# A change to a kernel

A Trainium2 kernel in raw Bass. Each change is traced through the code before it is run; then its result is given, and at the end why.

## The inputs

From the reference program:

~~~python
D_MODEL = 1024
BATCH = 1
SEQ = 1024
DEPTH = 1
HEAD_DIM = 64
QBLK = 128
RMS_EPS = 1e-6
NEG = -1e30
FORCE = 1e30
A_HEADS = 4
A_QK = HEAD_DIM // 2
A_V = HEAD_DIM
B_HEADS = 4
B_KV = 2
B_WINDOW = 128
C_HEADS = 8
C_KV = 2
CMP_LEN = 32
CMP_STRIDE = 16
CMP_HID = 128
SLC_LEN = 64
SLC_TOPN = 8
SLC_QBLK = 64
C_WINDOW = 512
A_W = A_HEADS * A_V
B_W = B_HEADS * HEAD_DIM
C_W = C_HEADS * HEAD_DIM
D_MIX = A_W + B_W + C_W
KV_B = B_KV * HEAD_DIM
KV_C = C_KV * HEAD_DIM
N_GATES = 3 * C_HEADS
SPLIT_SIZES = (A_W, A_W, A_W, A_W, B_W, KV_B, KV_B, B_W, C_W, KV_C, KV_C, KV_C, KV_C, KV_C, KV_C, N_GATES, C_W)
IN_COLS = 4 * A_W + 2 * B_W + 2 * KV_B + 2 * C_W + 6 * KV_C + N_GATES
kernel_name = 'hybrid_diffattn_swa_nsa_parallel_heads'
_drawn_inputs = setup_inputs
def setup_inputs(seed: int = 0) -> dict:
    key = jax.random.key(seed)
    ks = jax.random.split(key, 17)
    f32 = jnp.float32
    nrm = lambda k, shape, sc: jax.random.normal(k, shape, dtype=f32) * sc
    return {
        'x': nrm(ks[0], (BATCH, SEQ, D_MODEL), 1.0),
        'norm_w': 1.0 + nrm(ks[1], (DEPTH, D_MODEL), 0.02),
        'w_in': nrm(ks[2], (DEPTH, D_MODEL, IN_COLS), D_MODEL ** -0.5),
        'w_out': nrm(ks[3], (DEPTH, D_MIX, D_MODEL), D_MIX ** -0.5),
        'diff_lq1': nrm(ks[4], (DEPTH, A_QK), 0.1),
        'diff_lk1': nrm(ks[5], (DEPTH, A_QK), 0.1),
        'diff_lq2': nrm(ks[6], (DEPTH, A_QK), 0.1),
        'diff_lk2': nrm(ks[7], (DEPTH, A_QK), 0.1),
        'diff_subln': 1.0 + nrm(ks[8], (DEPTH, A_V), 0.02),
        'sinks': nrm(ks[9], (DEPTH, B_HEADS), 1.0),
        'cmp_pe_k': nrm(ks[10], (DEPTH, CMP_LEN, HEAD_DIM), 0.1),
        'cmp_pe_v': nrm(ks[11], (DEPTH, CMP_LEN, HEAD_DIM), 0.1),
        'cmp_wk1': nrm(ks[12], (DEPTH, CMP_LEN * HEAD_DIM, CMP_HID), (CMP_LEN * HEAD_DIM) ** -0.5),
        'cmp_wk2': nrm(ks[13], (DEPTH, CMP_HID, HEAD_DIM), CMP_HID ** -0.5),
        'cmp_wv1': nrm(ks[14], (DEPTH, CMP_LEN * HEAD_DIM, CMP_HID), (CMP_LEN * HEAD_DIM) ** -0.5),
        'cmp_wv2': nrm(ks[15], (DEPTH, CMP_HID, HEAD_DIM), CMP_HID ** -0.5),
        'final_norm': 1.0 + nrm(ks[16], (D_MODEL,), 0.02),
    }
def setup_inputs(seed=0):
    import zlib
    import numpy as np
    out = dict(_drawn_inputs(seed))
    spreads = {}
    factors = {'norm_w': 4.959,
     'diff_lq1': 4.69,
     'diff_lk1': 5.856,
     'diff_lq2': 8.0,
     'diff_lk2': 8.0,
     'diff_subln': 8.0,
     'sinks': 8.0,
     'cmp_pe_k': 8.0,
     'cmp_pe_v': 4.816,
     'cmp_wk1': 3.094,
     'cmp_wk2': 3.08,
     'final_norm': 2.86}
    for name, (base, spread) in spreads.items():
        noise = np.random.default_rng([zlib.crc32(name.encode()), seed]).standard_normal(out[name].shape)
        drawn = base * np.exp(spread * noise) if base else spread * noise
        out[name] = jnp.asarray(drawn.astype(out[name].dtype))
    for name, factor in factors.items():
        out[name] = (out[name] * factor).astype(out[name].dtype)
    return out
~~~

## The kernel

This version passes the check below. Parts that the changes do not touch are left out, as marked.

~~~python
from contextlib import ExitStack
import numpy as np
import concourse.bass as bass
from concourse import mybir
F32 = mybir.dt.float32
F32R = mybir.dt.float32r
F16 = mybir.dt.float16
BF16 = mybir.dt.bfloat16
I32 = mybir.dt.int32
ALU = mybir.AluOpType
ACT = mybir.ActivationFunctionType
AX = mybir.AxisListType
P = 128
D = 1024
S = 1024
KT = D // P
NT = S // P
HD = 64
# ... lines 19 to 23 left out
PSCALE = 2.0 ** 14
A_H, B_H, C_H, KV = 4, 4, 8, 2
RC = C_H // KV
LAM_INIT = 0.2
QT_ORDER = (7, 3, 6, 2, 5, 1, 4, 0)
CW = 640
BW = 256
NCMP = 63
SEL_T = 4
# ... lines 33 to 35 left out
KWKC, VC, QA, KA, QB, KBKS, QC, GATE = 0, 2, (3, 5), (4, 6), 7, 9, 11, 15
CHUNKS = 23
FIRST_OF = {"start": 0, "diff": 7, "swa": 16, "cmp": 18}
# ... lines 39 to 53 left out
    def link(self, ins):
        ins.then_inc(self.sem, 1)
        self.n += 1
        self.eng.wait_ge(self.sem, self.start + self.n)
# ... lines 58 to 62 left out
class FillSignals:
    def __init__(self, nc, ctx):
        def sem(name):
            return ctx.enter_context(nc.semaphore(name))
# ... lines 67 to 71 left out
class Seams:
    def __init__(self, nc, ctx):
        def sem(name):
            return ctx.enter_context(nc.semaphore(name))
# ... lines 76 to 82 left out
        self.n_scored, self.n_valued, self.n_headed = sem("n_scored"), sem("n_valued"), sem("n_headed")
        self.n_added, self.n_a_pool, self.w_loaded = sem("n_added"), sem("n_a_squared_then_normed"), sem("w_out_loaded")
class Filler:
    def __init__(self, nc, sig, ring, w_feat, xh, xl, banks, first, last, feat_dram, gate_dram):
        self.nc, self.ring, self.w, self.xh, self.xl, self.banks = nc, ring, w_feat, xh, xl, banks
        self.first, self.last, self.feat, self.gate = first, last, feat_dram, gate_dram
        self.halves = 2 * (last - first)
        self.sig, self.loads, self.splits, self.before, self.tanhs = sig, sig.loads, sig.splits, sig.halves, sig.tanhs
# ... lines 91 to 129 left out
        bank = self.banks[u % len(self.banks)]
# ... lines 131 to 142 left out
    def copy_out(self, act, u, scale=1.0):
# ... lines 144 to 147 left out
    def gate_tanh(self, act, u):
        act.wait_ge(self.sig.done, self.before + u + 1)
        act.wait_ge(self.sig.stored[u % 2], self.stores + 16 * (u // 2))
        self.nc.scalar.activation(self.ring.stage[:, u % 2, :], self.banks[u % len(self.banks)][:, :], ACT.Tanh,
                                  scale=0.5).then_inc(self.sig.tanh, 1)
# ... lines 153 to 168 left out
def start_phase(nc, sig, x, x_turned, norm_col, identity, w_val_a, w_val_b, w_feat, feat_dram, w1, w2k, w2v, pe_pairs, ident, xh, xl,
# ... lines 170 to 181 left out
    LAST = FIRST_OF["diff"]
# ... lines 183 to 187 left out
    with ExitStack() as ctx:
        def sb(name, shape):
            return ctx.enter_context(nc.sbuf_tensor(name, shape, F32))
        def sem(name):
            return ctx.enter_context(nc.semaphore(name))
# ... lines 193 to 206 left out
        tp = [ctx.enter_context(nc.psum_tensor(f"features{i}", [P, 512], F32)) for i in range(4)]
# ... lines 208 to 234 left out
        def turned(i):
# ... lines 236 to 326 left out
        def _(act):
# ... lines 328 to 368 left out
            def first_part(s, i):
# ... lines 370 to 372 left out
                for v, at, out in value_parts(s, i, 0):
                    nc.scalar.activation(out, by_head(nat[q % 4], at, out.shape[1]), ACT.Copy,
                                         scale=rv[:, i, v:v + 1]).then_inc(v_first, 1)
# ... lines 376 to 380 left out
            def evacuate_high(c):
                if c == SPLIT[0]:
                    act.wait_ge(consts_in, 16 * 9)
                for h in range(2):
                    act.wait_ge(f_done, 2 * c + h + 1)
                    act.wait_ge(f_out[h], 16 * c)
                    nc.scalar.activation(ring.stage[:, h, :].bitcast(F32R), tp[(2 * c + h) % 4][:, :], ACT.Copy,
                                         scale=qsc[:, 4 + QA.index(c):5 + QA.index(c)] if c in QA else 1.0).then_inc(part_high, 1)
# ... lines 389 to 452 left out
        def _(dve):
# ... lines 454 to 495 left out
            def evacuate_low(c):
                for h, copied in ((0, left), (1, right)):
# ... lines 498 to 500 left out
                    scale = qsc[:, 4 + QA.index(c):5 + QA.index(c)] if c in QA else 1.0
# ... lines 502 to 700 left out
def softmax_chunks(tiles_of_unit):
    runs = [chunks_of(t) for t in tiles_of_unit]
    before = [0]
    for r in runs:
        before.append(before[-1] + len(r))
    return runs, before
def transpose_run(pe, nc, dst, src, run, first, ident):
    for j, kt in enumerate(run):
        c = (kt - first) * P
        mm = nc.tensor.transpose(dst[:, j, :], src[:, c:c + P], ident[:, :])
    return mm
def values_run(nc, out, ph, pl, run, v_of_tile, opens, closes, parts=2):
    for j, kt in enumerate(run):
        v = v_of_tile(kt)
        for part in range(parts):
            nc.tensor.matmul(out, ph[:, j, :], v[:, part, :], start=(opens and j == 0 and part == 0), stop=False)
        for part in range(parts - 1):
            mm = nc.tensor.matmul(out, pl[:, j, :], v[:, part, :], start=False,
                                  stop=(closes and j == len(run) - 1 and part == parts - 2))
    return mm
# ... lines 721 to 727 left out
class SwaHead:
    LOADS = 1 + B_H // KV
    def __init__(self, nc, ctx, seam, stacks, tile, feat_dram):
# ... lines 731 to 736 left out
        self.high_made, self.ready = ctx.enter_context(nc.semaphore("b_stack_high")), seam.b_stack_ready
# ... lines 738 to 753 left out
    def high(self, act, j):
# ... lines 755 to 758 left out
        else:
            h = B_H // KV * c + i - 1
            self.nc.scalar.activation(self.qs[:, h, :], self.raw[:, i, :], ACT.Copy,
                                      scale=HD ** -0.5 / slope4(h)).then_inc(self.high_made, 1)
# ... lines 763 to 776 left out
def diff_phase(nc, sig, a_dram, feat_dram, gate_dram, w_feat, xh, xl, ring, stacks, va, ya, yr, ident, bias, bias_in, qsc,
               coef, a_stack_in, dist_swa, sinks, swa, seam, block):
    UN = A_H * NT
    tiles = [list(range(QT_ORDER[n % NT] + 1)) for n in range(UN)]
    runs, before = softmax_chunks(tiles)
    STACKED = 16 * 12
    PS, GS = 3, 4
    K = 3 * A_QK
    LEAD = 2
    with ExitStack() as ctx:
        def sb(name, shape, dt):
            return ctx.enter_context(nc.sbuf_tensor(name, shape, dt))
        def sem(name):
            return ctx.enter_context(nc.semaphore(name))
        qs, ks = stacks[0:K, 0:4, :], stacks[0:K, 4:8, :]
        pr = yr[:, 0:2 * PS, :]
        nmax = sb("a_negated_max", [P, 2 * PS], F32)
        sums = sb("a_sums", [P, 2 * PS], F32)
        pth = sb("a_probsT_high", [P, GS, 4, P], F16)
        ptl = sb("a_probsT_low", [P, GS, 4, P], F16)
# ... lines 797 to 799 left out
        tp = [ctx.enter_context(nc.psum_tensor(f"a_turned{i}", [P, 4, P], F32)) for i in range(2)]
        ov = ctx.enter_context(nc.psum_tensor("a_out", [P, 512], F32))
# ... lines 802 to 804 left out
        turned, t_high, t_low = sem("a_turned"), sem("a_turned_high"), sem("a_turned_low")
        valued, copied = seam.a_valued, seam.a_copied
# ... lines 807 to 842 left out
        def _(act):
# ... lines 844 to 849 left out
            def high_part(n):
                for r, run in enumerate(runs[n]):
# ... lines 852 to 856 left out
                    nc.scalar.activation(pth[:, g % GS, 0:k, :], tp[g % 2][:, 0:k, :], ACT.Copy,
                                         scale=PSCALE).then_inc(t_high, 1)
# ... lines 859 to 891 left out
        def _(dve):
            def add_bias(n, m):
# ... lines 894 to 902 left out
                nc.vector.tensor_tensor_reduce(out=pr[:, s, 0:w], in0=sc[m][:, at:at + w], in1=bias[:, S - w:S],
                                               scale=-slope4(h), scalar=BIG, op0=ALU.add, op1=ALU.min,
# ... lines 905 to 1002 left out
def swa_phase(nc, sig, feat_dram, gate_dram, w_feat, xh, xl, ring, stacks, vbs, vscale, yr, ident, lead, swa, seam, block):
    UN = B_H * NT
    RB = B_H // KV
    tiles = [list(range(max(n % NT - 1, 0), n % NT + 1)) for n in range(UN)]
    LOADS = swa.LOADS
    SS, TS, GS = 2, 2, 4
    HELD = lead.halves - 1
    yb = yr[:, 0:2, :].rearrange("p a n -> p (a n)").rearrange("p (t d) -> p t d", t=NT)
    with ExitStack() as ctx:
        def sb(name, shape, dt):
            return ctx.enter_context(nc.sbuf_tensor(name, shape, dt))
        def sem(name):
            return ctx.enter_context(nc.semaphore(name))
        qs, kh, kl, bias, nsink, sink = swa.qs, swa.kh, swa.kl, swa.bias, swa.nsink, swa.sink
        pr = sb("b_probs", [P, GS, BW], F32)
        pth = sb("b_probsT_high", [P, GS, 2, P], F16)
        ptl = sb("b_probsT_low", [P, GS, 2, P], F16)
# ... lines 1020 to 1023 left out
        tp = [ctx.enter_context(nc.psum_tensor(f"b_turned{i}", [P, 4, P], F32)) for i in range(TS)]
        ov = [ctx.enter_context(nc.psum_tensor(f"b_out{i}", [P, 512], F32)) for i in range(2)]
# ... lines 1026 to 1028 left out
        turned, t_high, t_low = sem("b_turned"), sem("b_turned_high"), sem("b_turned_low")
        valued, chain, headed = seam.b_valued, sem("b_chain"), seam.b_headed
# ... lines 1031 to 1056 left out
        def _(act):
# ... lines 1058 to 1066 left out
            def high_part(n):
# ... lines 1068 to 1071 left out
                nc.scalar.activation(pth[:, n % GS, 0:k, :], tp[n % TS][:, 0:k, :], ACT.Copy,
                                     scale=PSCALE).then_inc(t_high, 1)
# ... lines 1074 to 1088 left out
        def _(dve):
            ch = Chain(dve, chain)
            def add_bias(n):
# ... lines 1092 to 1096 left out
                nc.vector.tensor_tensor_reduce(out=pr[:, n % GS, 0:w], in0=sc[n % SS][:, 0:w], in1=bias[:, BW - w:BW],
                                               scale=-slope4(h), scalar=nsink[:, h:h + 1], op0=ALU.add, op1=ALU.min,
                                               accum_out=nmax[:, h, qt:qt + 1]).then_inc(biased, 1)
            def low_part(n):
                dve.wait_ge(t_high, n + 1)
                k = len(tiles[n])
                nc.vector.scalar_tensor_tensor(out=ptl[:, n % GS, 0:k, :], in0=tp[n % TS][:, 0:k, :], scalar=PSCALE,
                                               in1=pth[:, n % GS, 0:k, :], op0=ALU.mult,
                                               op1=ALU.subtract).then_inc(t_low, 1)
            def write_out(h):
# ... lines 1107 to 1111 left out
                dve.wait_ge(valued, NT * (h + 1))
                nc.vector.tensor_tensor(yb[:, :, HD * h:HD * (h + 1)],
                                        ov[h % 2][:, :].rearrange("p (q d) -> p q d", q=NT),
                                        s.unsqueeze(2).broadcast_to([P, NT, HD]), ALU.mult).then_inc(headed, 1)
# ... lines 1116 to 1137 left out
        def _(pe):
# ... lines 1139 to 1148 left out
            def turn(n):
                pe.wait_ge(exped, n + 1)
                if n >= TS:
                    pe.wait_ge(t_low, n + 1 - TS)
                transpose_run(pe, nc, tp[n % TS], pr[:, n % GS, :], tiles[n], tiles[n][0], ident).then_inc(turned, 1)
            def values(n):
                h, qt = n // NT, n % NT
                if qt == 0 and h >= 2:
                    pe.wait_ge(headed, h - 1)
                pe.wait_ge(t_low, n + 1)
                values_run(nc, ov[h % 2][:, HD * qt:HD * (qt + 1)], pth[:, n % GS], ptl[:, n % GS], tiles[n],
                           lambda kt: vbs[:, kt, h // RB, :, :], True, True).then_inc(valued, 1)
# ... lines 1161 to 1164 left out
            for n in range(UN):
                if n + 2 < UN:
                    scores(n + 2)
                if n == NT:
                    pe.wait_ge(sig.copied, fill.before)
# ... lines 1170 to 1175 left out
def cmp_phase(nc, sig, feat_dram, gate_dram, w_feat, xh, xl, ring, stacks, yr, ident, kch, kcl, vc3, vscale, glog, unsel,
# ... lines 1177 to 1182 left out
    with ExitStack() as ctx:
        def sb(name, shape, dt):
            return ctx.enter_context(nc.sbuf_tensor(name, shape, dt))
        def sem(name):
            return ctx.enter_context(nc.semaphore(name))
        bc = sb("s_bias_cmp", [P, NT * HD], F32)
        cp = sb("s_cmp_probs", [P, 2, NT * HD], F32)
        pth = sb("s_cmpT_high", [P, 2, 4, P], F16)
        ptl = sb("s_cmpT_low", [P, 2, 4, P], F16)
# ... lines 1192 to 1201 left out
        tp = [ctx.enter_context(nc.psum_tensor(f"s_cmp_turned{i}", [P, 4, P], F32)) for i in range(2)]
        ov = [ctx.enter_context(nc.psum_tensor(f"s_cmp_out{i}", [P, 512], F32)) for i in range(2)]
# ... lines 1204 to 1238 left out
        def _(act):
            def stack(j):
                act.wait_ge(raw_in[j % 2], 32 * (j // 2 + 1))
                if j == C_H:
                    act.wait_ge(sig.done, fill.before + fill.halves - 2)
                dst = qs[:, j, :] if j < C_H else khw
                nc.scalar.copy(dst, raw[:, j % 2, :]).then_inc(stack_high, 1)
            def c_exponential(h):
                act.wait_ge(c_shifted, h + 1)
                nc.scalar.activation(cp[:, h % 2, :], cp[:, h % 2, :], ACT.Exp, scale=slope8(h)).then_inc(c_exped, 1)
            def c_high_part(h):
# ... lines 1250 to 1252 left out
                nc.scalar.activation(pth[:, h % 2, :, :], tp[h % 2][:, :, :], ACT.Copy, scale=PSCALE).then_inc(c_high, 1)
            nc.scalar.activation(gate[:, :, :], glog[:, :, :], ACT.Exp, scale=-1.0).then_inc(gate_exp, 1)
# ... lines 1255 to 1273 left out
        def _(dve):
# ... lines 1275 to 1279 left out
            def over_blocks(v):
                return v.unsqueeze(2).broadcast_to([P, NT, HD])
            def shift(h):
# ... lines 1283 to 1289 left out
                nc.vector.tensor_tensor(x, x, over_blocks(cmax[:, h, :]), ALU.subtract).then_inc(c_shifted, 1)
            def norm(h):
# ... lines 1292 to 1296 left out
                nc.vector.tensor_tensor(x, x, over_blocks(csum[:, h, :]), ALU.mult).then_inc(c_normed, 1)
                dve.wait_ge(c_normed, h + 1)
                late = cp[:, h % 2, SEL_T * HD:NT * HD]
# ... lines 1300 to 1304 left out
            def c_low_part(h):
                dve.wait_ge(c_high, h + 1)
                nc.vector.scalar_tensor_tensor(out=ptl[:, h % 2, :, :], in0=tp[h % 2][:, :, :], scalar=PSCALE,
                                               in1=pth[:, h % 2, :, :], op0=ALU.mult, op1=ALU.subtract).then_inc(c_low, 1)
# ... lines 1309 to 1337 left out
            for br in (1, 2):
                ch.link(nc.vector.tensor_scalar(by_branch[:, :, br:br + 1], by_branch[:, :, br:br + 1],
                                                vscale[:, 1, br:br + 1], None, ALU.mult))
# ... lines 1341 to 1344 left out
            for h in range(C_H):
                if h + 1 < C_H:
# ... lines 1347 to 1356 left out
            c_low_part(C_H - 1)
            choose(1)
            c_write_out(C_H - 2)
            fill.gate_out(dve, LEAD + C_H - 1)
            c_write_out(C_H - 1)
        @block.gpsimd
        def _(pool):
            def stack(j):
                pool.wait_ge(stack_high, j + 1)
                if j < C_H:
                    low = qs[HD:P, j, :]
                    nc.gpsimd.tensor_tensor(low, raw[HD:P, j % 2, :], low.bitcast(F32), ALU.subtract).then_inc(q_ready, 1)
                else:
                    nc.gpsimd.tensor_tensor(klw, raw[:, j % 2, :], khw.bitcast(F32), ALU.subtract).then_inc(q_ready, 1)
# ... lines 1371 to 1375 left out
            for h in range(C_H):
                if h + 3 < C_H + 1:
# ... lines 1378 to 1381 left out
        def _(pe):
# ... lines 1383 to 1393 left out
            def c_turn(h):
# ... lines 1395 to 1397 left out
                for p in range(PAIRS):
                    mm = nc.tensor.transpose(tp[h % 2][:, p, :], cp[:, h % 2, P * p:P * (p + 1)], ident[:, :])
                mm.then_inc(c_turned, 1)
            def c_values(h):
# ... lines 1402 to 1404 left out
                for half in range(2):
                    for p in range(PAIRS):
                        part = slice(HD * half, HD * (half + 1))
                        mm = values_run(nc, ov[half][:, HD * p:HD * (p + 1)], pth[part, h % 2, p:p + 1, :],
                                        ptl[part, h % 2, p:p + 1, :], [0], lambda _: vc3[part, h // RC, :, :], True, True, 3)
                mm.then_inc(c_valued, 1)
            pe.wait_ge(sig.copied, fill.before - 1)
            fill.project(pe, 0, range(KT))
            c_scores(0)
            pe.wait_ge(sig.copied, fill.before)
# ... lines 1415 to 1417 left out
            for h in range(C_H):
                if h + 2 < C_H:
# ... lines 1420 to 1425 left out
            c_values(C_H - 1)
def nsa_phase(nc, feat_dram, gate_dram, stacks, vbs, vw, ya, yr, ident, vscale, glog, unsel, keys_high, keys_low, raw, wl, gates,
              lam_size, w_out, bf, bw, win_in, subln, sig, seam, block):
    HU = 2 * NT
    UN = C_H * HU
    tiles = []
# ... lines 1432 to 1440 stand in the diff
    MASK_COLS = [(0, 640), (640, 1408), (1408, 2304), (2304, 3328)]
    LAST = UN // NT - 1
    SPLIT_AT = (GU + 9, GU + 25, 6 * HU + 5)
    STACK_AT = {1: 1, 2: GU - NT + 2, 3: GU + 2}
    SQUARES_AT, SUMS_AT, RSTD_AT, NORM_AT = (7, 13), (12, 20), 24, (25, 29)
    MASK_AT = {qt: (i + i // 2, GU - NT + QT_ORDER.index(qt) + 3) for i, qt in enumerate(MASKED)}
    yc = yr[:, 2:6, :].rearrange("p a n -> p (a n)").rearrange("p (t d) -> p t d", t=NT)
    qs, gate = stacks, glog
    with ExitStack() as ctx:
        def sb(name, shape, dt):
            return ctx.enter_context(nc.sbuf_tensor(name, shape, dt))
        def sem(name):
            return ctx.enter_context(nc.semaphore(name))
        kh = [keys_high[:, 1, :], keys_high[:, 0, :]]
        kl = [keys_low[:, 1, :], keys_low[:, 0, :]]
        sub = sb("n_subln", [P, HD], F32)
        arms = sb("n_a_rstd", [P, NT * A_H], F32)
# ... lines 1458 to 1473 stand in the diff
        w_loaded, w_high, w_low = seam.w_loaded, sem("w_out_high"), sem("w_out_low")
        a_pool, a_vector = seam.n_a_pool, sem("n_a_sums_then_rstd")
        scored, biased, exped = seam.n_scored, sem("n_biased"), sem("n_exped")
        turned, t_high, t_low = sem("n_turned"), sem("n_turned_high"), sem("n_turned_low")
        valued, chain, headed, added = seam.n_valued, sem("n_chain"), seam.n_headed, seam.n_added
        inverted, gated, weighted = sem("n_sums_inverted"), sem("n_sums_gated"), sem("n_weighted")
        STORED = 16 * sig.stores
        def place(n):
            return n // HU, n % HU // NT, QT_ORDER[n % NT]
        def y_of(h):
# ... lines 1484 to 1489 stand in the diff
        def _(sp):
            def load_stack(j):
                if j >= 3:
# ... lines 1493 to 1512 left out
        def _(act):
            def exponentials(n):
                w = len(tiles[n]) * P
                hb, qt = n // NT, QT_ORDER[n % NT]
                act.wait_ge(biased, n + 1)
# ... lines 1518 to 1546 stand in the diff
            def a_sums(half):
                dve.wait_ge(a_pool, half + 1)
                cut = slice(NT // 2 * A_H * half, NT // 2 * A_H * (half + 1))
                nc.vector.tensor_reduce(arms[:, cut], squares[:, :].rearrange("p (h d) -> p h d", d=HD), AX.X,
# ... lines 1551 to 1560 left out
            def add_bias(n):
                w = len(tiles[n]) * P
                at = score_layout(len(tiles[n]))[0]
                h, br, qt = place(n)
# ... lines 1565 to 1571 stand in the diff
                    dve.wait_ge(masked, SEL_T * (h // RC) + MASKED.index(qt) + 1)
                    b = mb[:, MASK_COLS[qt - SEL_T][0]:MASK_COLS[qt - SEL_T][1]]
                nc.vector.tensor_tensor_reduce(out=pr[:, n % PS, 0:w], in0=sc[n % 2][:, at:at + w], in1=b,
# ... lines 1575 to 1587 stand in the diff
                nc.vector.reciprocal(s, s).then_inc(inverted, 1)
            def write_last():
                h, br = LAST // 2, LAST % 2
                s, last, out = sums[:, LAST % 4, :], red[:, LAST % 2, :, :], y_of(h)
# ... lines 1592 to 1599 stand in the diff
            add_bias(1)
            ch.link(nc.vector.tensor_scalar(small[:, 0:1], lam_size[:, :], 1.0 / PSCALE, vscale[:, 1, 0:1], ALU.mult, ALU.mult))
            ch.link(nc.vector.tensor_tensor(small[:, 1:2], small[:, 0:1], small[:, 0:1], ALU.mult))
            ch.link(nc.vector.tensor_scalar(small[:, 1:2], small[:, 1:2], 1.0 / HD, None, ALU.mult))
            ch.link(nc.vector.tensor_scalar(small[:, 2:3], small[:, 0:1], 0.5 * (1.0 - LAM_INIT), None, ALU.mult))
            for n in range(UN):
                if n + AHEAD < UN:
# ... lines 1607 to 1614 left out
            invert_sums(LAST)
            write_last()
        @block.gpsimd
        def _(pool):
            by_head = ya[:, :, :].rearrange("p t (h d) -> p (t h) d", d=HD)
            def stack(j):
# ... lines 1621 to 1625 left out
                nc.gpsimd.tensor_tensor(kl[j % 2], raw[:, j % 2, :], kh[j % 2].bitcast(F32),
                                        ALU.subtract).then_inc(k_ready, 1)
# ... lines 1628 to 1652 left out
            def split(s):
# ... lines 1654 to 1658 left out
                nc.gpsimd.tensor_tensor(wl[:, 2 * s:2 * s + 2, :], raw[:, :, :], high.bitcast(F32),
                                        ALU.subtract).then_inc(w_low, 1)
            def weigh_and_add(hb):
                h, br = hb // 2, hb % 2
# ... lines 1663 to 1669 stand in the diff
                if hb >= 1:
                    pool.wait_ge(added, hb)
                nc.gpsimd.tensor_tensor(out, out, part, ALU.add).then_inc(added, 1)
            pool.wait_ge(sig.done, sig.halves)
            for n in range(UN):
# ... lines 1675 to 1693 left out
        def _(pe):
            def scores(n):
                h, br, qt = place(n)
                c = h // RC
                if n % GU in (0, NT):
                    if (c, br) != (0, 0):
                        pe.wait_ge(k_ready, 2 * c + br)
# ... lines 1701 to 1703 left out
                first = tiles[n][0]
                parts = [(sc[n % 2][:, at:at + w], slice(first * P + key, first * P + key + w))
                         for at, key, w in score_layout(max(len(tiles[n]), 2))[1]]
                for out, keys in parts:
                    nc.tensor.matmul(out, q, kh[br][:, keys], start=True, stop=False)
                    mm = nc.tensor.matmul(out, q, kl[br][:, keys], start=False, stop=True)
# ... lines 1710 to 1732 stand in the diff
            pe.wait_ge(seam.s_summed, C_H)
            pe.wait_ge(sig.copied, sig.halves)
            for n in range(UN):
                if n + AHEAD < UN:
                    scores(n + AHEAD)
                turn(n)
                if n >= 2:
                    values(n - 2)
            values(UN - 2)
# ... lines 1742 to 1748 stand in the diff
        def sb(name, shape, dt):
            return ctx.enter_context(nc.sbuf_tensor(name, shape, dt))
        def sem(name):
            return ctx.enter_context(nc.semaphore(name))
# ... lines 1753 to 1762 left out
        tp = [ctx.enter_context(nc.psum_tensor(f"o_turned{i}", [P, 4, P], F32)) for i in range(4)]
        acc = [ctx.enter_context(nc.psum_tensor(f"o_acc{i}", [P, 512], F32)) for i in range(4)]
# ... lines 1765 to 1769 left out
        turned, gated, high, low = sem("o_turned"), sem("o_gated"), sem("o_high"), sem("o_low")
        done, added, squares, normed = sem("o_done"), sem("o_added"), sem("o_squares_then_roots"), sem("o_normed")
        @block.sync
        def _(sp):
            def load_gates(i):
                sp.wait_ge(gated, 2 * (i + 1 - GS))
                sp.dma_start(gates[:, i % GS, :, :],
                             gate_dram[:, :, i * P:(i + 1) * P].rearrange("k p n -> p k n")).then_inc(g_in[i % GS], 16)
            def load_x(i):
# ... lines 1779 to 1785 stand in the diff
            for i in range(NT):
                if i + GS < NT:
                    load_gates(i + GS)
# ... lines 1789 to 1795 left out
        def _(act):
            def high_part(i):
                if i >= 2:
                    act.wait_ge(done, 2 * i - 2)
                for h in range(2):
                    act.wait_ge(gated, 2 * i + h + 1)
                    nc.scalar.copy(yh[:, i % 2, 4 * h:4 * h + 4, :], yg[:, i % 2, 4 * h:4 * h + 4, :]).then_inc(high, 1)
            def square(i):
# ... lines 1804 to 1809 left out
                nc.scalar.activation(rs[:, i:i + 1], ss[:, i:i + 1], ACT.Sqrt, scale=1.0 / D, bias=epsc[:, 0:1]).then_inc(squares, 1)
            act.wait_ge(seam.w_loaded, W_LOADED)
            act.wait_ge(seam.n_scored, 2 * C_H * NT)
            nc.scalar.copy(wh[:, KT - 2:KT, :], raw[:, :, :]).then_inc(w_high, 1)
# ... lines 1814 to 1819 left out
        def _(dve):
            sc = Chain(dve, chain)
            nc.vector.memset(epsc[:, :], EPS).then_inc(eps_set, 1)
            def gate(i):
                if i >= GS:
                    dve.wait_ge(g_in[i % GS], 16 * (i // GS))
                for h in range(2):
                    dve.wait_ge(turned, 2 * i + h + 1)
# ... lines 1828 to 1830 left out
                    nc.vector.tensor_tensor(yg[:, i % 2, ks, :], tp[(2 * i + h) % 4][:, :, :], gates[:, i % GS, ks, :],
                                            ALU.mult).then_inc(gated, 1)
            def low_part(i):
                for h in range(2):
                    dve.wait_ge(high, 2 * i + h + 1)
                    ks = slice(4 * h, 4 * h + 4)
                    nc.vector.tensor_tensor(yl[:, i % 2, ks, :], yg[:, i % 2, ks, :], yh[:, i % 2, ks, :].bitcast(F32),
                                            ALU.subtract).then_inc(low, 1)
# ... lines 1839 to 1846 left out
            def normalise(i):
                dve.wait_ge(squares, 2 * i + 2)
                sc.link(nc.vector.reciprocal(rs[:, i:i + 1], rs[:, i:i + 1]))
# ... lines 1850 to 1856 stand in the diff
            nc.vector.tensor_tensor(wl[:, KT - 2:KT, :], raw[:, :, :], wh[:, KT - 2:KT, :].bitcast(F32),
                                    ALU.subtract).then_inc(w_low, 1)
            dve.wait_ge(rows_in, 16)
# ... lines 1860 to 1865 left out
        def _(pool):
            pool.wait_ge(low, 2)
            for i in range(1, NT):
                for h in range(2):
                    pool.wait_ge(high, 2 * i + h + 1)
                    ks = slice(4 * h, 4 * h + 4)
                    nc.gpsimd.tensor_tensor(yl[:, i % 2, ks, :], yg[:, i % 2, ks, :], yh[:, i % 2, ks, :].bitcast(F32),
                                            ALU.subtract).then_inc(low, 1)
        @block.tensor
        def _(pe):
# ... lines 1876 to 1881 left out
            def turn(i):
                for h in range(2):
                    if i >= 2:
                        pe.wait_ge(gated, 2 * i + h - 3)
# ... lines 1886 to 1892 stand in the diff
                for h in range(2):
                    cols = slice(512 * h, 512 * h + 512)
                    pe.wait_ge(high, 1)
# ... lines 1896 to 1917 left out
            pe.wait_ge(seam.n_added, BRANCHES - 4)
# ... lines 1919 to 1928 left out
def decoder_trunk(nc, x, x_turned, norm_col, w_feat, w_val_a, w_val_b, w_out, lams, subln, sinks, pe_pairs, cmp_w1, cmp_w2k, cmp_w2v, final_row,
# ... lines 1930 to 1933 left out
    with ExitStack() as ctx:
        def sb(name, shape, dt, scope=ctx):
            return scope.enter_context(nc.sbuf_tensor(name, shape, dt))
        ident = sb("identity", [P, P], F32)
        glog = sb("gate_logits", [P, NT, 3 * C_H], F32)
# ... lines 1939 to 1945 left out
        seam = Seams(nc, ctx)
# ... lines 1947 to 1952 left out
        vbs = sb("values_b_and_selected", [P, NT, 2 * KV, 2, HD], F16)
        vw = sb("values_window", [P, NT, KV, 2, HD], F16)
# ... lines 1955 to 1958 left out
        with ExitStack() as projected:
# ... lines 1960 to 1965 left out
            with ExitStack() as first:
                va = sb("values_a", [P, NT, A_H, 2, HD], F16, first)
                qsc = sb("query_scale", [P, 6], F32, first)
                lam_in = sb("a_lam_vectors", [P, 4, A_QK], F32, first)
                lam = sb("a_lam", [P, 8], F32, first)
                a_stack_in = [first.enter_context(nc.semaphore(f"a_stacks_in{i}")) for i in range(2)]
                start_phase(nc, sig, x, x_turned, norm_col, identity, w_val_a, w_val_b, w_feat, feat_dram, cmp_w1, cmp_w2k, cmp_w2v,
                            pe_pairs, ident, xh, xl, ring, stacks, ya, yr, va, vbs, vw, vscale, glog, kch, kcl, vc3, full_bias, full_in,
                            dist_full, query_scale, qsc, lams, lam_in, lam, lam_size, a_dram, a_stack_in, wr, seam, block)
                lead = diff_phase(nc, sig, a_dram, feat_dram, gate_dram, w_feat, xh, xl, ring, stacks, va, ya, yr, ident, full_bias, full_in,
                                  qsc, lam[:, 6:8], a_stack_in, dist_swa, sinks, swa, seam, block)
            swa_phase(nc, sig, feat_dram, gate_dram, w_feat, xh, xl, ring, stacks, vbs, vscale, yr, ident, lead, swa, seam, block)
            cmp_phase(nc, sig, feat_dram, gate_dram, w_feat, xh, xl, ring, stacks, yr, ident, kch, kcl, vc3, vscale, glog, unsel,
# ... lines 1979 to 1982 left out
        nsa_phase(nc, feat_dram, gate_dram, stacks, vbs, vw, ya, yr, ident, vscale, glog, unsel, keys_high, keys_low, raw, wl, gates,
                  lam_size, w_out, full_bias, win_bias, win_in, subln, sig, seam, block)
        out_phase(nc, x, gate_dram, final_row, out, out_stored, stacks, ya, yr, ident, raw, wl, gates, seam, block)
def _columns():
    r = np.arange
    qa, ka, va, ga, qb, kb, vb, gb = 0, 256, 512, 768, 1024, 1280, 1408, 1536
    qc, kc, vc, ks, vs, kw, vw, gl, gc = 1792, 2304, 2432, 2560, 2688, 2816, 2944, 3072, 3096
# ... lines 1990 to 1998 left out
def _constants():
# ... lines 2000 to 2013 left out
    scale = np.stack([HD ** -0.5 * np.where(np.arange(P) < HD, 1 / slope8(2 * c), 1 / slope8(2 * c + 1)) for c in range(4)]
# ... lines 2015 to 2052 left out
~~~

## The check

Each version is built for the chip and then run in the instruction-level simulator with its race detector on. The run must end, and the outputs must be finite and agree with the reference within bounds. A version can fail by a data race, a semaphore race, a deadlock, NaN or inf, wrong values, a read of memory that it has not written, or a refusal by the build. The simulator fills memory that was never written with NaN and refuses most reads of bytes that still belong to an earlier tile. The race detector takes semaphore waits and drains, with what follows from them, as order. Queue order serves between TensorE's matmuls and transposes, except in the row-tile case below; on another engine it does not order a compute instruction's write after an earlier compute instruction's read, whatever the distance. It also counts as data races, when nothing orders them, two engines on one PSUM bank and 32-partition quadrant, reads included; two matmuls from different row tiles of one tiling mode into one bank and quadrant; and two Pool instructions in which different Q7 cores both read or both write the same 16 partitions, the cores being counted from each operand's start partition. A wait on an engine's compute instruction covers its earlier compute instructions. Most reads of SBUF or PSUM bytes last written under another tensor's name are refused, padding included.

## Change 1, to the kernel above

~~~diff
--- before.py
+++ after.py
@@ -1432,9 +1432,8 @@
     for n in range(UN):
         qt = QT_ORDER[n % NT]
         tiles.append(list(range(max(qt - 4, 0), qt + 1)) if n % HU < NT else list(range(qt + 1)))
-    runs, before = softmax_chunks(tiles)
     AHEAD = 2
-    PS, TS, GS = 4, 3, 6
+    PS, TS, GS = 4, 2, 3
     GU = RC * HU
     SLABS = 3
     MASKED = [qt for qt in QT_ORDER if qt >= SEL_T]
@@ -1458,16 +1457,16 @@
         guess = sb("n_a_rsqrt", [P, 2, NT * A_H], F32)
         small = sb("n_a_small", [P, 4], F32)
         mb = sb("n_bias_chosen", [P, MASK_COLS[-1][1]], F32)
-        pth = sb("n_probsT_high", [P, GS, 4, P], F16)
+        pth = sb("n_probsT_high", [P, GS, NT, P], F16)
         red = sb("n_out", [P, 2, NT, HD], F32)
         squares = sb("n_a_squares", [P, S], F32)
         pr = sb("n_probs", [P, PS, S], F32)
-        ptl = sb("n_probsT_low", [P, GS, 4, P], F16)
+        ptl = sb("n_probsT_low", [P, GS, NT, P], F16)
         nmax = sb("n_negated_max", [P, 4, NT], F32)
         sums = sb("n_sums", [P, 4, NT], F32)
         sc = [ctx.enter_context(nc.psum_tensor(f"n_scores{i}", [P, (2 - i) * 512], F32)) for i in range(2)]
-        tp = [ctx.enter_context(nc.psum_tensor(f"n_turned{i}", [P, 4, P], F32)) for i in range(TS)]
-        ov = [ctx.enter_context(nc.psum_tensor(f"n_outp{i}", [P, 512], F32)) for i in range(2)]
+        tp = [ctx.enter_context(nc.psum_tensor(f"n_turned{i}", [P, NT, P], F32)) for i in range(TS)]
+        ov = ctx.enter_context(nc.psum_tensor("n_outp", [P, 512], F32))
         raw_in = [sem(f"n_raw_in{i}") for i in range(2)]
         consts_in, masked = sem("n_consts_in"), sem("n_bias_masked")
         stack_high, k_ready = sem("n_stack_high"), sem("n_keys_ready")
@@ -1484,6 +1483,9 @@
             return yc[:, :, HD * h:HD * (h + 1)]
         def gate_of(h, br):
             return gate[:, :, 3 * h + br:3 * h + br + 1]
+        def tiles_of(t, late):
+            first = 0 if late else 2
+            return t.rearrange("p (a q) d -> p a q d", a=2)[:, :, first:first + 2, :]
         def over_blocks(v):
             return v.unsqueeze(2).broadcast_to([P, NT, HD])
         @block.sync
@@ -1518,29 +1520,30 @@
                 nc.scalar.activation(pr[:, n % PS, 0:w], pr[:, n % PS, 0:w], ACT.Exp, scale=-1.0,
                                      bias=nmax[:, hb % 4, qt:qt + 1], accum_out=sums[:, hb % 4, qt:qt + 1]).then_inc(exped, 1)
             def high_part(n):
-                for i, run in enumerate(runs[n]):
-                    g = before[n] + i
-                    act.wait_ge(turned, g + 1)
-                    if g >= GS:
-                        act.wait_ge(valued, g + 1 - GS)
-                    k = len(run)
-                    nc.scalar.activation(pth[:, g % GS, 0:k, :], tp[g % TS][:, 0:k, :], ACT.Copy,
-                                         scale=PSCALE).then_inc(t_high, 1)
-            def bring_out(hb):
-                act.wait_ge(valued, before[NT * (hb + 1)])
-                if hb == 0:
+                act.wait_ge(turned, n + 1)
+                if n >= GS:
+                    act.wait_ge(valued, n + 1 - GS)
+                k = len(tiles[n])
+                nc.scalar.activation(pth[:, n % GS, 0:k, :], tp[n % TS][:, 0:k, :], ACT.Copy,
+                                     scale=PSCALE).then_inc(t_high, 1)
+            def bring_out(hb, late):
+                act.wait_ge(valued, NT * hb + NT // 2 * (1 + late))
+                if hb == 0 and not late:
                     for i in range(2):
                         act.wait_ge(sig.stored[i], STORED)
                 if hb >= 2:
                     act.wait_ge(added, hb - 1)
-                nc.scalar.copy(red[:, hb % 2, :, :], ov[hb % 2][:, :].rearrange("p (q d) -> p q d", q=NT)).then_inc(headed, 1)
+                nc.scalar.copy(tiles_of(red[:, hb % 2, :, :], late),
+                               tiles_of(ov[:, :].rearrange("p (q d) -> p q d", q=NT), late)).then_inc(headed, 1)
             exponentials(0)
             for n in range(UN):
                 if n + 1 < UN:
                     exponentials(n + 1)
                 high_part(n)
+                if n % NT == 6 and n // NT < LAST:
+                    bring_out(n // NT, 0)
                 if n % NT == 2 and n > NT:
-                    bring_out(n // NT - 1)
+                    bring_out(n // NT - 1, 1)
         @block.vector
         def _(dve):
             ch = Chain(dve, chain)
@@ -1565,7 +1568,7 @@
                 if n == 0:
                     dve.wait_ge(win_in, 16)
                 if n >= PS:
-                    dve.wait_ge(turned, before[n + 1 - PS])
+                    dve.wait_ge(turned, n + 1 - PS)
                 dve.wait_ge(scored, n + 1)
                 b = bw[:, CW - w:CW] if br == 0 else bf[:, S - w:S]
                 if br == 1 and qt >= SEL_T:
@@ -1575,13 +1578,10 @@
                                                scale=-slope8(h), scalar=BIG, op0=ALU.add, op1=ALU.min,
                                                accum_out=nmax[:, n // NT % 4, qt:qt + 1]).then_inc(biased, 1)
             def low_part(n):
-                for i, run in enumerate(runs[n]):
-                    g = before[n] + i
-                    dve.wait_ge(t_high, g + 1)
-                    k = len(run)
-                    nc.vector.scalar_tensor_tensor(out=ptl[:, g % GS, 0:k, :], in0=tp[g % TS][:, 0:k, :], scalar=PSCALE,
-                                                   in1=pth[:, g % GS, 0:k, :], op0=ALU.mult,
-                                                   op1=ALU.subtract).then_inc(t_low, 1)
+                dve.wait_ge(t_high, n + 1)
+                k = len(tiles[n])
+                nc.vector.scalar_tensor_tensor(out=ptl[:, n % GS, 0:k, :], in0=tp[n % TS][:, 0:k, :], scalar=PSCALE,
+                                               in1=pth[:, n % GS, 0:k, :], op0=ALU.mult, op1=ALU.subtract).then_inc(t_low, 1)
             def invert_sums(hb):
                 s = sums[:, hb % 4, :]
                 dve.wait_ge(exped, NT * (hb + 1))
@@ -1592,8 +1592,8 @@
                 dve.wait_ge(inverted, LAST + 1)
                 ch.link(nc.vector.tensor_tensor(s.unsqueeze(2), s.unsqueeze(2), gate_of(h, 2 - br), ALU.mult))
                 dve.wait_ge(added, LAST)
-                dve.wait_ge(valued, before[NT * (LAST + 1)])
-                ch.link(nc.vector.tensor_tensor(last, ov[LAST % 2][:, :].rearrange("p (q d) -> p q d", q=NT), over_blocks(s),
+                dve.wait_ge(valued, UN)
+                ch.link(nc.vector.tensor_tensor(last, ov[:, :].rearrange("p (q d) -> p q d", q=NT), over_blocks(s),
                                                 ALU.mult))
                 nc.vector.tensor_tensor(out, out, last, ALU.add).then_inc(headed, 1)
             add_bias(0)
@@ -1663,7 +1663,7 @@
                 s, part, out = sums[:, hb % 4, :], red[:, hb % 2, :, :], y_of(h)
                 pool.wait_ge(inverted, hb + 1)
                 nc.gpsimd.tensor_tensor(s.unsqueeze(2), s.unsqueeze(2), gate_of(h, 2 - br), ALU.mult).then_inc(gated, 1)
-                pool.wait_ge(headed, hb + 1)
+                pool.wait_ge(headed, 2 * (hb + 1))
                 pool.wait_ge(gated, hb + 1)
                 nc.gpsimd.tensor_tensor(part, part, over_blocks(s), ALU.mult).then_inc(weighted, 1)
                 pool.wait_ge(weighted, hb + 1)
@@ -1710,23 +1710,19 @@
                 mm.then_inc(scored, 1)
             def turn(n):
                 pe.wait_ge(exped, n + 1)
-                for i, run in enumerate(runs[n]):
-                    g = before[n] + i
-                    if g >= TS:
-                        pe.wait_ge(t_low, g + 1 - TS)
-                    transpose_run(pe, nc, tp[g % TS], pr[:, n % PS, :], run, tiles[n][0], ident).then_inc(turned, 1)
+                if n >= TS:
+                    pe.wait_ge(t_low, n + 1 - TS)
+                transpose_run(pe, nc, tp[n % TS], pr[:, n % PS, :], tiles[n], tiles[n][0], ident).then_inc(turned, 1)
             def values(n):
                 h, br, qt = place(n)
                 hb = n // NT
                 g_of = h // RC
-                if n % NT == 0 and hb >= 2:
-                    pe.wait_ge(headed, hb - 1)
-                for i, run in enumerate(runs[n]):
-                    g = before[n] + i
-                    pe.wait_ge(t_low, g + 1)
-                    values_run(nc, ov[hb % 2][:, HD * qt:HD * (qt + 1)], pth[:, g % GS], ptl[:, g % GS], run,
-                               lambda kt: vbs[:, kt, KV + g_of, :, :] if br == 1 else vw[:, kt, g_of, :, :],
-                               i == 0, i == len(runs[n]) - 1).then_inc(valued, 1)
+                if n % (NT // 2) == 0 and hb >= 1:
+                    pe.wait_ge(headed, 2 * hb - 1 + (n % NT) // (NT // 2))
+                pe.wait_ge(t_low, n + 1)
+                values_run(nc, ov[:, HD * qt:HD * (qt + 1)], pth[:, n % GS], ptl[:, n % GS], tiles[n],
+                           lambda kt: vbs[:, kt, KV + g_of, :, :] if br == 1 else vw[:, kt, g_of, :, :],
+                           True, True).then_inc(valued, 1)
             pe.wait_ge(seam.s_q_ready, C_H + 1)
             scores(0)
             scores(1)
@@ -1742,7 +1738,7 @@
             values(UN - 1)
 def out_phase(nc, x, gate_dram, final_row, out, stored, stacks, ya, yr, ident, raw, wl, gates, seam, block):
     GS, XS = 2, len(stored)
-    W_LOADED, BRANCHES = 16 * (2 + KT // 2), 2 * C_H
+    W_LOADED, BRANCHES, HEADED = 16 * (2 + KT // 2), 2 * C_H, 2 * (2 * C_H - 1) + 1
     yb = yr[:, 0:2, :].rearrange("p a n -> p (a n)").rearrange("p (t d) -> p t d", t=NT)
     yc = yr[:, 2:6, :].rearrange("p a n -> p (a n)").rearrange("p (t d) -> p t d", t=NT)
     with ExitStack() as ctx:
@@ -1779,7 +1775,7 @@
                 if i >= XS:
                     sp.wait_ge(stored[i % XS], 16 * (i // XS))
                 sp.dma_start(res[:, i % XS, :], x[i * P:(i + 1) * P, :]).then_inc(x_in[i % XS], 16)
-            sp.wait_ge(seam.n_headed, BRANCHES)
+            sp.wait_ge(seam.n_headed, HEADED)
             load_x(0)
             load_x(1)
             sp.dma_start(fn[:, :], final_row.partition_broadcast(P)).then_inc(rows_in, 16)
@@ -1850,7 +1846,7 @@
                 nc.vector.scalar_tensor_tensor(out=res[:, i % XS, :], in0=res[:, i % XS, :], scalar=rs[:, i:i + 1],
                                                in1=fn[:, :], op0=ALU.mult, op1=ALU.mult).then_inc(normed, 1)
             dve.wait_ge(seam.w_loaded, W_LOADED)
-            dve.wait_ge(seam.n_headed, BRANCHES)
+            dve.wait_ge(seam.n_headed, HEADED)
             gate(0)
             low_part(0)
             dve.wait_ge(w_high, 1)
@@ -1886,7 +1882,7 @@
                     for k in range(4):
                         if (i, h, k) == (0, 1, 3):
                             pe.wait_ge(seam.n_added, BRANCHES - 1)
-                            pe.wait_ge(seam.n_headed, BRANCHES)
+                            pe.wait_ge(seam.n_headed, HEADED)
                         mm = nc.tensor.transpose(tp[(2 * i + h) % 4][:, k, :], branch(i, 4 * h + k), ident[:, :])
                     mm.then_inc(turned, 1)
             def project_first():
~~~

### Trace

1. The diff, hunk by hunk.
- 1432: `runs, before` removed; TS goes 3→2, GS 6→3.
- 1458: `pth`, `ptl` become [P,3,8,128] F16; `tp` becomes two tensors [P,8,128] F32; `ov` becomes one tensor [P,512] F32.
- 1484: new `tiles_of`.
- 1518: `high_part` is one activation per unit; `bring_out(hb, late)` copies half of `ov`, called at n%8==6 and n%8==2; `headed` rises twice per hb.
- 1565: `turned` wait becomes `n + 1 - PS`.
- 1575: `low_part` is one instruction per unit.
- 1592: `write_last` waits `valued` ≥ UN and reads the single `ov`.
- 1663: Pool waits `headed` ≥ 2(hb+1).
- 1710: `turn` and `values` run per unit; a new `headed` wait every 4 units.
- 1742 to 1886: `HEADED` = 31 replaces BRANCHES in three `n_headed` waits.

2. PSUM space. `sc[0]` is 1024 fp32, 2 banks; `sc[1]` is 512, 1 bank. Before: 3 + 3×1 + 2×1 = 8 banks. After: each `tp` is 8×128×4 = 4096 B, 2 banks, so 3 + 4 + 1 = 8 banks. The Trainium skill, PSUM — Partial Sum Buffer, gives 8 banks of 2 KiB per partition, so the total fits exactly. Each transpose writes `dst[:, j, :]`, 512 B at offset 512j, inside one bank.

3. SBUF space. `pth` was 6×4×128×2 = 6144 B and is now 3×8×128×2 = 6144 B; `ptl` likewise. No growth.

4. Operands. The activation and the `scalar_tensor_tensor` read up to 1024 fp32 from `tp`, across two banks. The Trainium skill, Advanced Engine Details and Errata, says trn2 can read several PSUM banks in one instruction. `low_part` has a single PSUM input. `tiles_of` yields [P,2,2,64] on both sides of the copy, with partitions in dim 0. Nothing here is illegal.

5. The `tp`, `pr`, `pth`, `ptl` rings. UN = 128, and `turned`, `t_high`, `t_low`, `valued` now count one per unit.
- turn(2) rewrites `tp[0]` after `t_low` ≥ 1, which is low_part(0); low_part(0) waited `t_high` ≥ 1, so both readers are done. turn(127) waits `t_low` ≥ 126, low_part(125), the previous user of `tp[1]`.
- ScalarE and VectorE read `tp[n % 2]` in turn, separated by `dve.wait_ge(t_high, n + 1)`.
- add_bias(4) rewrites `pr` slot 0 after `turned` ≥ 1, turn(0), its last reader.
- high_part(3) rewrites `pth` slot 0 after `valued` ≥ 1. low_part(3) inherits this through `t_high` ≥ 4 for `ptl`.
- values(n) reads k ≤ 8 tiles, all written by high_part(n) and low_part(n), behind `t_low` ≥ n+1.
These rings are sound.

6. Can the rings deadlock? TensorE issues scores(n+2), turn(n), values(n-2). high_part(n) needs `valued` ≥ n-2, values(n-3), issued a trip before turn(n). The `headed` wait at values(8) asks for 2·1-1+0 = 1: bring_out(0,0), issued after high_part(6), needing `valued` ≥ 4. At values(12) it asks for 2: bring_out(0,1), issued after high_part(10), needing `valued` ≥ 8. values(12) is issued after turn(14), and high_part(10) needs only turn(10) and values(7). No cycle appears in the printed lines; the VectorE and Pool loop bodies are partly left out.

7. Counts of `headed`. LAST = 15. Early copies run for hb 0..14 (`n // NT < LAST`), 15 of them. Late copies run at n = 10, 18, …, 122, for hb 0..14, another 15. `write_last` adds 1. The total is 31 = HEADED. Pool's wait 2(hb+1) is reached by bring_out(hb,1), so both halves of `red` are there. The largest TensorE wait is at n = 124: 30-1+1 = 30, met by the late copy at n = 122. `write_last` waits `valued` ≥ 128, so its increment follows all 30. `red` slot reuse keeps `added` ≥ hb-1 in both halves. The counts agree.

8. Do the halves match the order of units? QT_ORDER is (7,3,6,2,5,1,4,0). With a=2, qt = 4a+q. Early takes q = 2,3, so tiles 2,3,6,7, the first four units, behind `valued` ≥ 8hb+4. Late takes q = 0,1, tiles 0,1,4,5, behind `valued` ≥ 8hb+8. By address, values(8) rewrites tile 7 after the early copy, and values(12) rewrites tile 5 after the late copy. Each accumulation group opens and closes inside one `values_run`, so `start=True` clears bits only of finished groups and leaves their data. By bytes the scheme holds.

9. By bank it is a different question. `ov` is 512 fp32, one bank, and both the matmuls and the copies cover all 128 partitions. Is bring_out(0,0) ordered against values(4) to values(7), which write tiles 5,1,4,0 of that bank?
- The copy is issued after high_part(6), which waits `turned` ≥ 7 and `valued` ≥ 4; the copy itself waits `valued` ≥ 4 and `sig.stored`.
- TensorE order is turn(5), values(3), scores(8), turn(6), values(4). So `turned` ≥ 7 covers values(3) and earlier; values(4) is issued after turn(6) and is not covered.
- values(4): `n % (NT // 2) == 0` holds but `hb >= 1` does not, so there is no `headed` wait. Its only wait is `t_low` ≥ 5, from low_part(4), from high_part(4), which precedes the copy on ScalarE.
- The queue ahead of values(4) waited `exped` ≥ 7, exponentials(6), issued in trip 5, again before the copy. scores(8) has left-out lines 1701 to 1703; they predate the change and the early copy.
So neither side waits for the other: ScalarE reads the bank while TensorE writes other columns of it. The Trainium skill, PSUM — Partial Sum Buffer, states that two engines on one bank and quadrant collide even on disjoint columns, and the check counts this as a data race.

10. A middle trip and the last. The late copy bring_out(0,1) follows high_part(10), covering `valued` ≥ 8 and turn(10); values(8) comes after turn(10) and waits only `headed` ≥ 1 and `t_low` ≥ 9, so it is also unordered with that copy. For hb = 7: the early copy follows high_part(62); values(60) waits `headed` ≥ 14, bring_out(6,1), whereas this copy is number 15. The last, bring_out(14,1) at n = 122, meets values(120), which waits 29 while that copy is number 30. The conflict repeats at every half. The removed pair `ov[hb % 2]` kept reader and writer in separate banks.

11. Remaining places. `write_last` reads `ov` after `valued` ≥ 128, when no matmul is left, and values(124) waited for the last ScalarE copy, so VectorE has the bank alone. All eight tiles of hb 15 are written by then. The `sig.stored` waits now stand before the first write of `red`, at n = 6, and the later copies follow them on the same queue. `out_phase` waits on 31, the final count.

12. Weighing. Space, counts, indices and byte-level reuse all close. The one fault is the shared bank: the first ScalarE copy, bring_out(0,0) after high_part(6), and the matmuls of values(4) touch bank `n_outp` with no wait in either direction. The missing order is structural and recurs 30 times. The forecast is a data race, a PSUM bank conflict on `ov`, first met at n = 6 of `nsa_phase`.

Verdict before the run: it fails with a data race (chance of passing: 5 in 100).

### Result

The version failed with a data race.

~~~text
PsumBankConflict: PSUM bank conflict (core 0): Activation READ(n_outp) and the earlier PE WRITE(n_outp) both use PSUM bank 7, partitions 0-31, and nothing orders them: the earlier instruction is PE instruction #3122 and engine Activation is only synchronized with PE instructions through #3098.
Prior Instruction I-8013 :  PE Matmult out=[dt.float32@n_outp_set+64:[[512, 128], [1, 64]]] in=[dt.float16@values_window_set+256:[[2048, 128], [1, 64]], dt.float16@n_probsT_low_set+2176:[[3072, 128], [1, 128]]] start_tensor_calc=False stop_tensor_calc=True tile_size=(128, 128) tile_position=(0, 0)  update:S[n_valued]++1
Current Instruction I-6231 : ACT TensorCopy wait:S[fill_stored1]>=368 out=[dt.float32@n_out_set+128:[[1024, 128], [256, 2], [1, 128]]] in=[dt.float32@n_outp_set+128:[[512, 128], [256, 2], [1, 128]]]  update:S[n_headed]++1
~~~

## Trying a fix

Step 9 found this: `bring_out(0, 0)`, the Activation read of `n_outp` bank 7, meets PE #3122, the closing matmul of `values(5)`, ordered only through #3098. With all eight banks used, each half's first `values` must wait for the preceding half's copy.

~~~diff
--- before.py
+++ after.py
@@ -1718,6 +1718,6 @@
                 hb = n // NT
                 g_of = h // RC
-                if n % (NT // 2) == 0 and hb >= 1:
-                    pe.wait_ge(headed, 2 * hb - 1 + (n % NT) // (NT // 2))
+                if n % (NT // 2) == 0 and n > 0:
+                    pe.wait_ge(headed, min(n // (NT // 2), 2 * LAST))
                 pe.wait_ge(t_low, n + 1)
                 values_run(nc, ov[:, HD * qt:HD * (qt + 1)], pth[:, n % GS], ptl[:, n % GS], tiles[n],
~~~

`values(4)` now waits for copy 1 and `values(8)` for copy 2; each copy already waits for the half before it, so reads and writes of bank 7 alternate. Copy 1 needs `turn(6)` and `values(3)`, both queued before `values(4)`. The cap of 30 keeps `values(124)` from waiting for `write_last`. The new risk is a cycle through `added` and the left-out Pool loop; its older work makes that unlikely. Chance of passing: 88 in 100.

The patched version passed the check.

The run confirms that the alternating waits end the bank 7 conflict and close no cycle, also through the left-out Pool loop, where the forecast guessed; no chip was tried. The patch cures the fault and gives up TensorE's overlap with 30 copies. The "must" before the patch is too strong: odd units have at most 4 tiles, so `tp[1]` could yield a bank for a second `ov`.

## Why change 1 failed

The rule comes from the check and the page cited in step 9: two engines on one bank and quadrant collide even on disjoint columns. On a chip an overlap gives status 1004 and mostly wrong reads (not run). Before the change a copy read one `ov[hb % 2]` while matmuls filled the other, and `pe.wait_ge(headed, hb - 1)` guarded the reuse of each.

The trace in hindsight. Step 9 decided it by leaving byte addresses for the bank and testing the waits in both directions. Step 12 named values(4) as the partner; the message names values(5), unordered for the same reason. Of the four units step 9 asked about, values(6) and values(7) are ordered: turn(8) waits `exped` ≥ 9, which exponentials(8) gives and which is issued after the copy. Step 1's "twice per hb" fails for hb 15, where only `write_last` raises `headed`, once, as step 7 counts.

The failing run settles that the build accepted the eight banks of step 2 and the operands of step 4. Step 6 rested on left-out VectorE and Pool loop bodies, and step 9 on left-out lines of `scores`; the message shows the latter gave no order. The patched version ran to the end with the single `ov`, the 31 increments of step 7 and the halves of step 8.

To carry over. When engines share a PSUM bank, as after a change that merges two alternating tensors into one, list for each ScalarE or VectorE access every access of another engine to that bank and quadrant, whatever its columns, and find the semaphore waits or drains that order the two.
